# A change to a kernel

A Trainium2 kernel in Tile. Each change is traced through the code before it is run; then its result is given, and at the end why.

## The inputs

From the reference program:

~~~python
D_MODEL = 1024
BATCH = 1
SEQ = 256
DEPTH = 2
GRID_W = 64
CTX_LEN = 256
HEAD_DIM = 64
N_BRANCH = 4
BRANCH_W = 512
Q_BLOCK = 128
ROPE_BASE = 10000.0
EPS = 1e-6
NEG = -1e30
WIN_HEADS = 8
WIN_KV_HEADS = 2
WIN_RADIUS = 128
WIN_BLOCK = 128
DIF_HEADS = 4
DIF_QK_DIM = 64
DIF_V_DIM = 128
NAT_HEADS = 8
NAT_WIN_ROWS = 8
NAT_WIN_COLS = 16
MLA_HEADS = 8
MLA_NOPE = 64
MLA_ROPE = 32
MLA_V = 64
MLA_Q_LORA = 256
MLA_KV_LORA = 128
N_EXPERTS = 16
N_GROUPS = 4
TOP_K = 2
D_EXPERT = 512
MOE_BLOCK = 256
IN_SIZES = (WIN_HEADS * HEAD_DIM, WIN_KV_HEADS * HEAD_DIM, WIN_KV_HEADS * HEAD_DIM,
            DIF_HEADS * 2 * DIF_QK_DIM, DIF_HEADS * 2 * DIF_QK_DIM, DIF_HEADS * DIF_V_DIM,
            NAT_HEADS * HEAD_DIM, NAT_HEADS * HEAD_DIM, NAT_HEADS * HEAD_DIM,
            MLA_Q_LORA, MLA_KV_LORA + MLA_ROPE, N_BRANCH * D_MODEL)
D_IN = sum(IN_SIZES)
kernel_name = 'hybrid_gated_mixers_grouped_moe_diffusion_block'
~~~

The reference program's inputs, by name, type and shape:

~~~text
x: float32 [1, 256, 1024]
c: float32 [1, 1024]
ctx: float32 [1, 256, 1024]
c_ctx: float32 [1024]
ada_w: float32 [2, 1024, 6144]
ada_b: float32 [2, 6144]
norm1_g: float32 [2, 1024]
norm2_g: float32 [2, 1024]
w_in: float32 [2, 1024, 8352]
win_q_norm: float32 [2, 64]
win_k_norm: float32 [2, 64]
win_sink: float32 [2, 8]
dif_q_norm: float32 [2, 64]
dif_k_norm: float32 [2, 64]
dif_lambda: float32 [2, 4, 64]
dif_subln: float32 [2, 128]
nat_q_norm: float32 [2, 64]
nat_k_norm: float32 [2, 64]
nat_rpb: float32 [2, 8, 15, 31]
mla_q_a_norm: float32 [2, 256]
mla_wq_b: float32 [2, 256, 768]
mla_kv_a_norm: float32 [2, 128]
mla_wkv_b: float32 [2, 128, 1024]
mla_q_norm: float32 [2, 96]
mla_k_norm: float32 [2, 96]
w_branch: float32 [2, 4, 512, 1024]
w_out: float32 [2, 1024, 1024]
router_w: float32 [1024, 16]
router_b: float32 [16]
moe_w1: float32 [2, 16, 1024, 512]
moe_w3: float32 [2, 16, 1024, 512]
moe_w2: float32 [2, 16, 512, 1024]
~~~

## The kernel

This version passes the check below. Parts that the changes do not touch are left out, as marked.

~~~python
import math
from contextlib import ExitStack
import numpy as np
import concourse.bass as bass
import concourse.tile as tile
from concourse import mybir
from concourse._compat import with_exitstack
F32 = mybir.dt.float32
F32R = mybir.dt.float32r
BF16 = mybir.dt.bfloat16
I32 = mybir.dt.int32
AF = mybir.ActivationFunctionType
OP = mybir.AluOpType
# ... lines 14 to 16 left out
P = 128
D = 1024
KT = D // P
# ... lines 20 to 79 left out
class Stream:
# ... lines 81 to 87 left out
    def add(self, loads, kts, w, split=True):
# ... lines 89 to 96 left out
    def issue(self):
        while self.nd < min(len(self.pieces), self.lim) and (self.live < self.cap or self.spare):
# ... lines 99 to 101 left out
            pc["own"] = self.live < self.cap
            if pc["own"]:
# ... lines 104 to 106 left out
                tiles = self.spare.pop(0)
            pc["raw"] = tiles
            n = min(k * w, self.width // len(tiles))
            for (p0, p1, s) in pc["loads"]:
                for c in range(0, k * w, n):
                    t = tiles[c // n][p0:p1]
                    if n >= w:
                        self.nc.sync.dma_start(t[:, :n].rearrange("p (k w) -> p k w", w=w), s[:, c // w:(c + n) // w])
                    else:
                        self.nc.sync.dma_start(t[:, :n], s[:, c // w, c % w:c % w + n])
            self.nd += 1
    def _split(self, upto):
        while self.ns <= min(upto, len(self.sub) - 1):
            i, k = self.sub[self.ns]
            if i >= min(self.lim, self.slim):
                return
            pc = self.pieces[i]
            self.issue()
            if pc["raw"] is None:
                return
            w, g = pc["w"], pc["g"]
            n = self.width // len(pc["raw"])
            raw = pc["raw"][k * w // n][:, k * w % n:k * w % n + g * w]
            hi = self.pool.tile([P, 512], F32R, name="whi", tag="whi", bufs=BUFS["whi"])
            lo = self.pool.tile([P, 512], F32R, name="wlo", tag="wlo", bufs=BUFS["whi"])
            self.hlb(hi[:, :g * w], lo[:, :g * w], raw, self.ns)
            for q in range(g):
                pc["hl"][k + q] = (hi[:, q * w:(q + 1) * w], lo[:, q * w:(q + 1) * w])
            pc["left"] -= g
            if pc["left"] == 0 and pc["own"]:
                self.live -= 1
            self.ns += 1
    def hl(self, i, k, ahead=True):
        pc = self.pieces[i]
        s = pc["s0"] + k // pc["g"]
        self._split(s)
        if ahead:
            self._split(s + BUFS["whi"] - 1)
        self.issue()
        return pc["hl"][k]
    def raw(self, i):
        self.issue()
        return self.pieces[i]["raw"][0]
    def done(self, i):
        self.live -= 1
SP2, SP4 = 0, 1
ADA_ORDER = ((1, 0), (0, 1), (0, 2), (1, 1), (1, 2))
NC = 2
ADA_AT = {"S1": (1, 3, 12, 1), "S2": (2, 2, 20, 1)}
BUFS = {"whi": 4, "b8": 7, "t4": 10, "t2": 12, "qp": 8, "yh": 2}
@with_exitstack
def kernel_body(ctx: ExitStack, tc: tile.TileContext, a, out, dbg=None, depth=L):
    nc = tc.nc
    dbg = dbg or {}
    ctx.enter_context(tc.manual_schedule(engines={mybir.EngineType.SP}))
    gp = ctx.enter_context(tc.tile_pool(name="gp", bufs=1))
    psp = ctx.enter_context(tc.tile_pool(name="psp", bufs=1, space=PSUM))
    dr = ctx.enter_context(tc.tile_pool(name="dr", bufs=1, space=DRAM))
    mm = nc.tensor.matmul
    tp = nc.tensor.transpose
    act = nc.scalar.activation
    V = nc.vector
    G = nc.gpsimd
    def mark(name):
        if "mark" in dbg:
            dbg["mark"](nc, name)
    def acc(name="acc"):
        return psp.tile([P, 512], F32, name=name, tag="acc", bufs=4)
    def psS(i):
        return psp.tile([P, 512], F32, name=f"S{i}", tag=f"S{i}", bufs=1)
    def psT():
        return psp.tile([P, 512], F32, name="T", tag="T", bufs=2)
    def b8(name="b8"):
        return gp.tile([P, 2048], F32, name=name, tag="b8", bufs=BUFS["b8"])
    def b8r(name):
        return gp.tile([P, 2048], F32R, name=name, tag="b8", bufs=BUFS["b8"])
    def t4(name="t4"):
        return gp.tile([P, 1024], F32, name=name, tag="t4", bufs=BUFS["t4"])
    def t2(name="t2"):
        return gp.tile([P, 512], F32, name=name, tag="t2", bufs=BUFS["t2"])
    def t2r(name):
        return gp.tile([P, 512], F32R, name=name, tag="t2", bufs=BUFS["t2"])
    def small(n=8):
        return gp.tile([P, n], F32, name="sml", tag=f"sml{n}", bufs=16)
    def r2(lo):
        t = "yl" if lo else "yh"
        return gp.tile([P, 512], F32R, name=t, tag=t, bufs=BUFS["yh"])
    def pmul(o, i, s, s2=1.0):
        G.tensor_scalar(o, i, s, s2, op0=OP.mult, op1=OP.mult)
    QX = V.tensor_copy
    ev = [0]
# ... lines 198 to 203 left out
    def parts(hi, lo, src):
        act(hi, src, AF.Copy)
        V.tensor_tensor(lo, src, hi, op=OP.subtract)
    def transposes(src, kts):
        pt = psT()
# ... lines 209 to 211 left out
    def mm3(o, s, whl, start, stop):
        mm(o, s[0], whl[0], start=start, stop=False)
        mm(o, s[0], whl[1], start=False, stop=False)
        mm(o, s[1], whl[0], start=False, stop=stop)
# ... lines 216 to 221 left out
    cc = gp.tile([P, 2, KT], F32, name="cc")
    nc.sync.dma_start(cc[:, 0], a["c"].rearrange("o (p k) -> p (o k)", p=P))
    nc.sync.dma_start(cc[:, 1], a["c_ctx"].rearrange("(p k) -> p k", p=P))
    ws = Stream(nc, gp, "t4", 3, 1024, lambda hi, lo, raw, n: parts(hi, lo, raw))
# ... lines 226 to 240 left out
    AB = [[gp.tile([P, 2, KT], F32, name=f"A{l}"), gp.tile([P, 2, KT], F32, name=f"B{l}")] for l in range(L)]
    AB2 = [[gp.tile([P, 2, KT], F32, name=f"A2{l}"), gp.tile([P, 2, KT], F32, name=f"B2{l}")] for l in range(L)]
    ada_ids, IDS, E_IDS = {}, [dict() for _ in range(L)], {}
    def plan_ada(l, r):
        v = a["ada_w"][l].rearrange("(p k) n -> p k n", p=P)
        ada_ids[l, r] = [wa.add([(0, P, v[:, kt:kt + 1, r * 2048:(r + 1) * 2048])], 1, 2048, split=False) for kt in range(KT)]
    def plan_ada0():
        v = a["ada_w"][0].rearrange("(p k) n -> p k n", p=P)
        for c in range(4):
            for o in (D, 0):
                wa.add([(0, P, v[:, :, o + c * 256:o + (c + 1) * 256])], KT, 256, split=False)
    def plan_in0():
        for key in ("wkv", "wq"):
            IDS[0][key] = []
        for k0 in range(0, KT, 2):
# ... lines 256 to 261 left out
    def plan_in(l, key, c0, w):
        ids = IDS[l].setdefault(key, [])
        kts = 2 if w > 256 else 4
        for k0 in range(0, KT, kts):
# ... lines 266 to 268 left out
    def plan_branch(l, n, j):
        ids = IDS[l].setdefault(("b", n, j), [])
        wb = a["w_branch"][l][n]
        cs = slice(j * 512, j * 512 + 512)
        for k0 in range(0, 4, 2):
            if n == 0:
                loads = [(0, 64, wb[k0 * 64:(k0 + 2) * 64, cs].rearrange("(k p) n -> p k n", p=64)),
                         (64, 128, wb[256 + k0 * 64:256 + (k0 + 2) * 64, cs].rearrange("(k p) n -> p k n", p=64))]
            else:
                loads = [(0, P, wb[k0 * P:(k0 + 2) * P, cs].rearrange("(k p) n -> p k n", p=P))]
# ... lines 279 to 284 left out
    def plan_out(l):
        for p in range(NT[l] // 2):
            for j in range(2):
                ids = IDS[l]["o", p, j] = []
                for k0 in range(0, KT, 2):
                    i = ws.add([(0, P, a["w_out"][l][k0 * P:(k0 + 2) * P, j * 512:(j + 1) * 512].rearrange("(k p) n -> p k n", p=P))], 2, 512)
                    ids += [(i, 0), (i, 1)]
    def plan_expert(l, e, which):
        ids = E_IDS.setdefault((l, e, which), [])
        if which < 2:
            w = a["moe_w1"] if which == 0 else a["moe_w3"]
            for k0 in range(0, KT, 4):
# ... lines 297 to 333 left out
    def run_main(steps, extra=(), hold=0, within=0):
# ... lines 335 to 337 left out
        for i, s in enumerate(steps):
# ... lines 339 to 350 left out
            for _ in range(k):
# ... lines 352 to 362 left out
    cst32 = gp.tile([P, KT, 32], F32, name="cs32")
    V.memset(cst32, 0.0)
    csil = gp.tile([P, 2, KT], F32, name="csil")
# ... lines 366 to 381 left out
    def ada_round(l, r, final=None, bank=None, nxt=None):
        st = {}
        def step(kt):
# ... lines 385 to 392 left out
            for g in range(4):
                mm(st["pm"][32 * g:32 * g + 32, :], cst32[:, kt, :], raw[:, g * 512:(g + 1) * 512],
                   start=kt == 0, stop=kt == KT - 1, tile_position=(0, 32 * g))
            wa.done(ada_ids[l, r][kt])
            wa.issue()
            if kt == KT - 1:
                ms = t2("modsb")
                V.tensor_tensor(ms, st["pm"], st["ab"], op=OP.add)
                if r == 2:
                    V.scalar_tensor_tensor(ms[0:64], ms[0:64], 1.0, st["n2"][0:64], op0=OP.add, op1=OP.mult)
                if final is not None:
                    final(ms)
                for s in range(2 if r else 0):
                    nc.scalar.dma_start(modd[l][s, r * 2048:(r + 1) * 2048].rearrange("(g n) -> g n", g=4), ms[s:P:32, :])
        return [lambda kt=kt: step(kt) for kt in range(KT)]
# ... lines 408 to 413 left out
        pt = psT()
# ... lines 415 to 417 left out
    def ada0(c):
        pm = psT()
        for h in range(2):
            raw = wa.raw(2 * c + h)
            for kt in range(KT):
# ... lines 423 to 427 left out
        ms = t2("modsb")
        V.tensor_copy(ms, pm)
        pt = transposes(ms, range(4))
        r = small()
        V.tensor_reduce(r.rearrange("p (s b) -> p b s", s=2), pt.rearrange("p (b g w) -> p b w g", b=4, g=4)[:, :, 0:2], axis=AX.X, op=OP.add)
        ks = slice(2 * c, 2 * c + 2)
        def bs(v):
            return v[:, None, ks].to_broadcast([P, 2, 2])
# ... lines 436 to 438 left out
        V.tensor_tensor(A_[:, :, ks], rv[:, :, 0], bs(dT[:, 8:16]), op=OP.add)
        V.tensor_tensor(B_[:, :, ks], rv[:, :, 1], bs(dT[:, 0:8]), op=OP.add)
    def make_AB(l):
        def final(ms):
            pt = transposes(ms, range(4))
# ... lines 444 to 449 left out
    def make_AB2(l, r):
        def final(ms):
            pt = transposes(ms, range(4))
# ... lines 453 to 459 left out
    def rstd_of(ss, n, scale):
        r = small()[:, :n]
        G.tensor_scalar(r, ss, scale, EPS, op0=OP.mult, op1=OP.add)
        G.tensor_tensor(r, r, nhalf[:, :n], op=OP.pow)
        return r
    def new_hT():
        return [gp.tile([P, KT, 512], F32R, name="hT", tag=f"hT{i}") for i in range(2)]
# ... lines 467 to 512 left out
    def attention_layer(l, T, hT):
# ... lines 514 to 520 left out
        def proj_steps(key, w, tiles, evac_):
            accs = {}
            idl = ids[key]
            def step(n):
                whl = ws.hl(*idl[n])
                for t in tiles:
                    if n == 0:
                        accs[t] = acc()
                    tok = slice(t * P, (t + 1) * P)
                    mm3(accs[t][:, :w], (hT[0][:, n, tok], hT[1][:, n, tok]), whl, n == 0, n == KT - 1)
                    if n == KT - 1:
                        evac_(t, accs[t])
            return [lambda n=n: step(n) for n in range(KT)]
# ... lines 534 to 566 left out
        def qk_post(nats, tiles, H, gname, dst, lo=None):
# ... lines 568 to 571 left out
            def p2(t):
# ... lines 573 to 577 left out
                else:
                    for i in range(2):
                        r, x = slice(i * 64, i * 64 + 64), slice(64 - i * 64, 128 - i * 64)
# ... lines 581 to 610 left out
        def std_slots(operands, vsel, yT, pairs, sink=False, bias=None, mask=False):
            units = [(pi, t) for pi in pairs for t in QT]
            P_, PT = {}, {}
            def scores(pi, t):
                tok = slice(t * P, (t + 1) * P)
                k0, nk = (0, 512) if t < 2 else (256, 256)
                prods = operands(pi, tok, slice(k0, k0 + nk))
# ... lines 618 to 625 left out
            def trans(pi, t):
                n = 4 if t < 2 else 2
                if t % 2 == 0:
                    PT[pi, t // 2] = [t4("pT") for _ in range(2)]
# ... lines 630 to 654 left out
        def dif_slots(operands, Vt, yT):
# ... lines 656 to 658 left out
            def scores(h, t):
                tok = slice(t * P, (t + 1) * P)
                k0, nk = (0, 512) if t < 2 else (256, 256)
                pts, nm = softmax2(operands(h, tok, slice(k0, k0 + nk)), nk)
# ... lines 663 to 710 left out
        def heads(q, k):
            qs, ql, rows = [qp() for _ in range(2)], qp(), [slice(i * 64, (i + 1) * 64) for i in range(2)]
# ... lines 713 to 719 left out
        def stage_win():
# ... lines 721 to 725 left out
                    w["V"] = gp.tile([P, 512], F32, name="wV", tag="wV").rearrange("p (t n) -> p t n", t=4)
# ... lines 727 to 729 left out
                V.tensor_copy(w["V"][:, t, :], ps[:, P:2 * P])
                if t == 3:
                    posts.extend(qk_post({t: nats["wk", t] for t in AT}, AT, 2, "wkn", *w["kT"]))
            def kv(t):
                ps = acc()
                tok = slice(t * P, (t + 1) * P)
                for n in range(KT):
                    mm3(ps[:, :256], (hT[0][:, n, tok], hT[1][:, n, tok]), ws.hl(*idl[n], ahead=t == 3), n == 0, n == KT - 1)
# ... lines 738 to 746 left out
            def slots():
                def ops(pi, tok, ks):
                    return heads(w["qT"].rearrange("p (b n) -> p b n", b=4)[:, pi, tok], [v[:, ks] for v in w["kT"]])
                return std_slots(ops, lambda b, pi, i: w["V"][:, b, i * 64:(i + 1) * 64], y_of(0), range(4), sink=True, mask=True)
            return steps, slots
        def stage_qkv(pre, gq, gk, br):
# ... lines 753 to 758 left out
            def ev_k(t, ps):
                nat_evac(pre + "k")(t, ps)
                if t == AT[-1]:
                    w["kT"] = [b8r(pre + "kT") for _ in range(2)]
# ... lines 763 to 768 left out
            def ops(pi, tok, ks):
                return heads(w["qT"].rearrange("p (b n) -> p b n", b=4)[:, pi, tok],
                             [v.rearrange("p (b n) -> p b n", b=4)[:, pi, ks] for v in w["kT"]])
# ... lines 772 to 793 left out
        def stage_mla():
# ... lines 795 to 823 left out
            def lora_items(hf):
# ... lines 825 to 838 left out
                def k1(t):
                    if "V" not in w:
                        w["V"] = b8("mV").rearrange("p (t n) -> p t n", t=4)
                    if K[hf] is None:
                        K[hf] = [b8r("mkT").rearrange("p (h n) -> p h n", h=4) for _ in range(2)]
                    ps = psT()
                    mm(ps, w["aT"][:, 2, t * P:(t + 1) * P], w["wkv"][:, hf * 512:hf * 512 + 512], start=True, stop=True)
                    n = t2("nat")
                    nv = n[:, :384].rearrange("p (h d) -> p h d", h=4)
                    pv = ps.rearrange("p (h d) -> p h d", h=4)
                    act(nv[:, :, 0:64], pv[:, :, 0:64], AF.Copy)
                    V.tensor_copy(w["V"][:, t, hf * 256:(hf + 1) * 256].rearrange("p (h d) -> p h d", h=4), pv[:, :, 64:128])
                    G.tensor_scalar(nv[:, :, 64:96], w["kr"][:, t, None, :].to_broadcast([P, 4, 32]), 1.0, 1.0, op0=OP.mult, op1=OP.mult)
                    nats["mk", hf, t] = n
                    ct, stt = tab("mkn", t)
                    norm_heads(nv, 4, 96, ct, stt, 64)
                def tr(key, dst, t):
                    pt = psT()
                    for h in range(4):
                        tp(pt[0:96, h * P:(h + 1) * P], nats[key, hf, t][:, h * 96:(h + 1) * 96], ident)
                    src = pt[0:96, :].rearrange("p (h n) -> p h n", h=4)
                    if key == "mk":
                        parts(*[v[0:96, :, t * P:(t + 1) * P] for v in dst[hf]], src)
                    else:
                        evac(dst[hf][0:96, :, t * P:(t + 1) * P], src)
                return [load] + lagged([lambda t=t: k1(t) for t in AT] + [lambda t=t: q1(t) for t in QT],
                              [lambda t=t: tr("mk", K, t) for t in AT] + [lambda t=t: tr("mq", Q, t) for t in QT])
            def slots(hf):
                def ops(pi, tok, ks):
                    h0 = 2 * pi % 4
                    r = []
                    for i in range(2):
                        q, k = Q[hf][0:96, h0 + i, tok], [v[0:96, h0 + i, ks] for v in K[hf]]
                        hi, lo = (qp()[0:96] for _ in range(2))
                        act(hi, q, AF.Copy)
                        G.tensor_tensor(lo, q, hi, op=OP.subtract)
                        r.append([(i, hi, k[0], True, False), (i, hi, k[1], False, False), (i, lo, k[0], False, True)])
                    return r
                return std_slots(ops, lambda b, pi, i: w["V"][:, b, (2 * pi + i) * 64:(2 * pi + i + 1) * 64], y_of(3), range(2 * hf, 2 * hf + 2))
            return steps, lora_items, slots
        def merge_steps(n):
            steps = []
            for j in range(2):
# ... lines 882 to 888 stand in the diff
                    parts(ysp[k][0][:, :ntok], ysp[k][1][:, :ntok], y[n][:, k, :ntok])
                def then(f, k, ysplit=ysplit):
                    f()
                    ysplit(k)
                gs[-2] = lambda f=gs[-2], then=then: then(f, 0)
                gs[-1] = lambda f=gs[-1], then=then: then(f, 1)
                steps += gs
                def b_step(k, j=j, Gt=Gt, ysp=ysp, accs=accs, ysplit=ysplit):
                    whl = ws.hl(*ids["b", n, j][k])
                    for t in QT:
                        if k == 0:
                            accs[t] = acc()
                        tok = slice(t * P, (t + 1) * P)
                        mm3(accs[t], (ysp[k][0][:, tok], ysp[k][1][:, tok]), whl, k == 0, k == 3)
                        if k == 3:
                            if t not in mtile:
# ... lines 905 to 913 stand in the diff
                steps += [lambda k=k, b_step=b_step: b_step(k) for k in range(4)]
            return steps
        return stage_win, stage_qkv, stage_mla, merge_steps, mtile
    mark("ada0")
    xts = []
    for t in range(4):
        xt = t4("xt")
        s = a["x"] if t < 2 else a["ctx"]
        nc.sync.dma_start(xt, s[(t % 2) * P:(t % 2 + 1) * P, :])
        xts.append(xt)
    for n, q in ((2, 2), (4, 3)):
        wa.lim, ws.lim = n, q
        wa.issue()
        ws.issue()
    wa.lim, ws.lim = KT, 1 << 30
    wa.issue()
    xnT = [b8("xnT").rearrange("p (k n) -> p k n", k=4) for _ in range(2)]
    for t in range(4):
        xn = t4("xn")
        ss = small()
        act(xn, xts[t], AF.Square, accum_out=ss[:, 0:1])
        r = rstd_of(ss[:, 0:1], 1, 1.0 / D)
        V.tensor_scalar(xn, xts[t], r, None, op0=OP.mult)
        for half in range(2):
            pt = transposes(xn, range(half * 4, half * 4 + 4))
            evac(xnT[half][:, :, t * P:(t + 1) * P], pt.rearrange("p (k n) -> p k n", k=4))
    load_dT()
    hT = new_hT()
    def h0(kt):
        hf = t2("hf")
        x_ = xnT[kt // 4][:, kt % 4]
        A_, B_ = AB[0]
        V.tensor_scalar(hf[:, 0:256], x_[:, 0:256], A_[:, 0, kt:kt + 1], B_[:, 0, kt:kt + 1], op0=OP.mult, op1=OP.add)
        act(hf[:, 256:512], x_[:, 256:512], AF.Identity, scale=A_[:, 1, kt:kt + 1], bias=B_[:, 1, kt:kt + 1])
        parts(hT[0][:, kt], hT[1][:, kt], hf)
    def steps0(ev_kv, ev_q):
        pq = [acc() for _ in range(4)]
        pk = [psS(i) for i in range(2)]
        def products(kt):
            for key, ps, w in (("wkv", [pk[t // 2][:, (t % 2) * 256:(t % 2) * 256 + 256] for t in range(4)], 256), ("wq", pq, 512)):
                whl = ws.hl(*IDS[0][key][kt])
                for t in range(4):
                    tok = slice(t * P, (t + 1) * P)
                    first, end = (t % 2 == 0, t % 2 == 1) if w == 256 else (True, True)
                    mm3(ps[t], (hT[0][:, kt, tok], hT[1][:, kt, tok]), whl, first and kt == 0, end and kt == KT - 1)
                    if kt == KT - 1 and (w == 512 or end):
# ... lines 960 to 975 left out
    rw = gp.tile([P, KT, NE], F32, name="rw")
# ... lines 977 to 984 left out
    for l in range(depth):
        last = l == depth - 1
        nT = NT[l]
        QT = list(range(nT))
        ns = 1 if last else 2
# ... lines 990 to 1000 left out
        wa.cap = 0 if last else 5
# ... lines 1002 to 1008 left out
        if not last:
            wa.cap = 3
        if last:
# ... lines 1012 to 1019 left out
        def side_mla():
            for hf in range(2):
                side.extend(lora(hf))
                side.append(lambda hf=hf: side.__setitem__(slice(0, 0), u_mla(hf)))
        mark(f"S2 mwin,pmla|adif {l}")
        if last:
# ... lines 1026 to 1035 left out
        if last:
# ... lines 1037 to 1051 left out
        if last:
# ... lines 1053 to 1060 left out
        if not last:
# ... lines 1062 to 1064 left out
        run_main(merge_steps(2))
        mark(f"mT {l}")
        hT = new_hT()
        for half in range(2):
            for t in QT:
                pt = transposes(mt[t], range(half * 4, half * 4 + 4))
                o = [hT[i][:, half * 4:half * 4 + 4, t * P:(t + 1) * P] for i in range(2)]
                parts(o[0], o[1], pt.rearrange("p (k n) -> p k n", k=4))
        mark(f"wout {l}")
        def rt(shape, name, dt=F32):
            return gp.tile([P] + shape, dt, name=name, tag=name)
        def bc(s, c0, name):
            g = t4(name)
            nc.sync.dma_start(g, bass.AP(tensor=modd[l].tensor, offset=modd[l].offset + s * 6 * D + c0, ap=[[0, P], [1, D]]))
            return g
        wm.cap = 7
        wm.issue()
        ws.cap = 2
        xt = {}
        for t in QT:
            xt[t] = t4("xt")
            s = ((a["x"] if t < 2 else a["ctx"])[(t % 2) * P:(t % 2 + 1) * P, :]) if l == 0 else xd[t * P:(t + 1) * P, :]
            nc.sync.dma_start(xt[t], s)
        g1 = [bc(s, 2 * D, "g1") for s in range(ns)]
        rwA = rt([KT, 2, NE], "rwA")
        lb = rt([2, NE], "lb")
        wk = t2("wk")
        wv, ls = wk[:, 0:2 * KT * NE].rearrange("p (s k e) -> p s k e", s=2, k=KT), wk[:, 2 * KT * NE:2 * KT * NE + 2 * NE]
        for s in range(2):
            V.tensor_tensor(rwA[:, :, s], rw, AB2[l][0][:, s, :, None].to_broadcast([P, KT, NE]), op=OP.mult)
            G.tensor_tensor(wv[:, s], rw, AB2[l][1][:, s, :, None].to_broadcast([P, KT, NE]), op=OP.mult)
        V.tensor_reduce(ls, wv.rearrange("p s k e -> p s e k"), axis=AX.X, op=OP.add)
        pt = psT()
        mm(pt[:, 0:2 * NE], C("one").to_broadcast([P, P]), ls, start=True, stop=True)
        V.tensor_copy(lb, pt[:, :2 * NE].rearrange("p (s e) -> p s e", s=2))
        lgp = {}
        lg = rt([nT, NE], "lg")
        rr, hp, sss = {}, {}, {}
        def finish(t, j, ps):
            s = t // 2
            if j == 0:
                sss[t] = small()
# ... lines 1107 to 1113 stand in the diff
            if t not in lgp:
                lgp[t] = psS(t % 2)
            pt = transposes(xt[t], range(j * 4, j * 4 + 4))
            xT = t2("xT")
            act(xT, pt, AF.Copy)
            for g in range(4):
                mm(lgp[t][32 * g:32 * g + 32, 0:P], rwA[:, j * 4 + g].rearrange("p s e -> p (s e)"), xT[:, g * P:(g + 1) * P],
                   start=j == 0, stop=j == 1, tile_position=(0, 32 * g))
            if j == 1:
                rr[t] = ss[:, 4:5]
                G.tensor_tensor(rr[t], ss[:, 3:4], nhalf[:, 0:1], op=OP.pow)
                us, u = t2("us")[:, 0:P], lgp[t][:, P:P + NE]
                evac(us, lgp[t][:, 0:P])
                mm(u, us, C("sel")[:, s * NE:(s + 1) * NE], start=True, stop=True)
                V.scalar_tensor_tensor(lg[:, t], u, rr[t], lb[:, s], op0=OP.mult, op1=OP.add)
        def second_norm(t):
            if last:
                hp[t] = [tuple(gp.tile([P, 512], F32R, name="hp", tag="t2", bufs=BUFS["t2"]) for _ in range(2)) for _ in range(2)]
                for half in range(2):
                    x_ = xt[t][:, half * 512:half * 512 + 512]
                    act(hp[t][half][0], x_, AF.Copy, scale=rr[t])
                    V.scalar_tensor_tensor(hp[t][half][1], x_, rr[t], hp[t][half][0], op0=OP.mult, op1=OP.subtract)
                return
            h2 = t4("h2")
            for half in range(2):
                hs = slice(half * 512, half * 512 + 512)
                V.scalar_tensor_tensor(h2[:, hs], xt[t][:, hs], rr[t], A2[t // 2][:, hs], op0=OP.mult, op1=OP.mult)
                (V if t == 2 else G).tensor_tensor(h2[:, hs], h2[:, hs], B2[t // 2][:, hs], op=OP.add)
            nc.scalar.dma_start(h2d[l][t * P:(t + 1) * P, :], h2)
        def hpk(t, k, i):
            return hp[t][k // 4][i][:, (k % 4) * P:(k % 4 + 1) * P]
        A2, B2 = {}, {}
        np_ = nT // 2
        def products(p, j):
            ps = [acc() for _ in range(2)]
            def step(k):
                whl = ws.hl(*IDS[l]["o", p, j][k])
                for i in range(2):
                    tok = slice((2 * p + i) * P, (2 * p + i + 1) * P)
                    mm3(ps[i], (hT[0][:, k, tok], hT[1][:, k, tok]), whl, k == 0, k == KT - 1)
            return [lambda k=k: step(k) for k in range(KT)], [lambda i=i: finish(2 * p + i, j, ps[i]) for i in range(2)]
        todo = []
        for p in range(nT // 2):
            for j in range(2):
# ... lines 1158 to 1163 left out
                if j == 1:
                    def norms(p=p):
                        A2[p], B2[p] = bc(p % ns, 4 * D, "A2"), bc(p % ns, 3 * D, "B2")
                    if p == 0:
                        todo += ([] if last else [norms]) + [lambda t=t: second_norm(t) for t in QT[:np_]]
# ... lines 1169 to 1172 left out
        if not last:
            w2 = gp.tile([P, 4096], F32, name="w2", tag="hT1")
            wm.spare = [[w2[:, 0:2048]], [w2[:, 2048:4096]]] + [[t2("w2") for _ in range(4)] for _ in range(SP2)] + [[t4("w2") for _ in range(2)] for _ in range(SP4)]
# ... lines 1176 to 1184 left out
            n = 0
            for k in range(2):
                Rk = R[:, k, :nT * P].rearrange("p (t s) -> p t s", t=nT)
                V.tensor_tensor(Rk, iota[:, None, :].to_broadcast([P, nT, P]), r[:, k, :, None].to_broadcast([P, nT, P]), op=OP.is_equal)
                for t in range(nT):
                    mm(lp[:, 0:c * NE], Rk[:, t], src[:, k, t], start=n == 0, stop=n == 2 * nT - 1)
                    n += 1
            return lp
        def wlist(blk, wl):
            lp = to_slots(blk, mvw, 3)
            V.tensor_reduce(wl, lp[:, 0:3 * NE].rearrange("p (c e) -> p e c", c=3), axis=AX.X, op=OP.add)
        def lists(blk, gi, si):
            lp = to_slots(blk, mv, 3)
            pg = (1, 2) if nT == 4 else (0, 1)
            ps = (1, 0) if nT == 4 else (0, 2)
            pc = rt([NE], "pc")
            V.tensor_scalar(pc, lp[:, pg[0] * NE:pg[0] * NE + NE], NOROW, None, op0=OP.add)
            for o, c in ((gi, pg[1]), (si, ps[1])):
                V.tensor_tensor(o, pc, lp[:, c * NE:(c + 1) * NE], op=OP.add)
        def gather(g, ix):
            G.indirect_dma_start(out=g, out_offset=None, in_=h2d[l], in_offset=bass.IndirectOffsetOnAxis(ap=ix, axis=0),
                                 bounds_check=nT * P - 1, oob_is_err=False)
        def scatter(yt, ix):
            G.indirect_dma_start(out=fd[l], out_offset=bass.IndirectOffsetOnAxis(ap=ix, axis=0), in_=yt, in_offset=None,
                                 bounds_check=2 * nT * P - 1, oob_is_err=False)
        def x_parts(g, slot, xe):
            s = slice(slot * P, (slot + 1) * P)
            ks = [slice(half * 4, half * 4 + 4) for half in range(2)]
            x_halves(g, [[v[:, k, s] for v in xe[:2]] for k in ks])
        def x_halves(g, dst, hf=None):
            for half in range(2):
                pt = transposes(g, range(half * 4, half * 4 + 4))
                if hf is not None:
                    for k in range(4):
                        kt = half * 4 + k
                        V.tensor_scalar(hf[:, k * P:(k + 1) * P], pt[:, k * P:(k + 1) * P], AB2[l][0][:, 0, kt:kt + 1], AB2[l][1][:, 0, kt:kt + 1], op0=OP.mult, op1=OP.add)
                    pt = hf
                parts(*dst[half], pt.rearrange("p (k n) -> p k n", k=4))
        def act_in(h1, h3, w):
            s1 = t2("s1")
            act(s1, h1, AF.Silu)
            V.scalar_tensor_tensor(s1, s1, w, h3, op0=OP.mult, op1=OP.mult)
# ... lines 1227 to 1235 stand in the diff
            act(yt[:, 512:1024], py[1], AF.Copy)
            return yt
        fs = {}
        def load_f(t):
            f = b8("yg").rearrange("p (k n) -> p k n", k=2)
            nc.sync.dma_start(f, fd[l].rearrange("(k t p) n -> t p k n", k=2, p=P)[t])
            for j in range(2):
                cs = slice(j * 512, (j + 1) * 512)
                G.tensor_tensor(f[:, 0, cs], f[:, 0, cs], f[:, 1, cs], op=OP.add)
            fs[t] = f[:, 0]
        def y_parts(py):
            r = []
            for j in range(2):
                hi, lo = (gp.tile([P, 512], F32R, name="yp", tag="t2", bufs=BUFS["t2"]) for _ in range(2))
                y = py[j]
                if last:
                    y = t2("yg")
                    V.tensor_tensor(y, py[j], g2[0][:, j * 512:(j + 1) * 512], op=OP.mult)
                parts(hi, lo, y)
                r.append((hi, lo))
            return r
        def combine(t, terms, js=range(2)):
            for j in js:
                ps = acc("f")
                n = 2 * len(terms)
                i = 0
                for oht, yp in terms:
                    for q in range(2):
                        mm(ps, oht[:, t * P:(t + 1) * P], yp[j][q], start=i == 0, stop=i == n - 1)
                        i += 1
                cs = slice(j * 512, (j + 1) * 512)
                if t in fs:
                    tmp = fs[t][:, cs]
                    V.tensor_tensor(tmp, ps, tmp, op=OP.add)
                    (G if j else V).tensor_tensor(tmp, tmp, g2[t // 2][:, cs], op=OP.mult)
                else:
                    tmp = ps
                V.tensor_tensor(xt[t][:, cs], xt[t][:, cs], tmp, op=OP.add)
        g2 = [bc(0, 5 * D, "g2")] if last else []
        def overflow():
            nblk = -(-nT * P // CAP)
            if nblk > 1:
# ... lines 1278 to 1284 stand in the diff
                        hf = t2("hf")
                        for t in range(2 * nT):
                            nc.sync.dma_start(fd[l][t * P:(t + 1) * P, :], xg)
                        for t in QT:
                            V.tensor_scalar(raw, xt[t], rr[t], None, op0=OP.mult)
                            nc.sync.dma_start(h2d[l][t * P:(t + 1) * P, :], raw)
                    ix_, sx_, wx_ = rt([NE], "oidx", I32), rt([NE], "osdx", I32), rt([NE], "owl")
                    for blk in range(1, nblk):
                        with tc.If(mxr > blk * CAP):
                            lists(blk, ix_, sx_)
                            wlist(blk, wx_)
                            nc.sync.dma_start(lsw[l].rearrange("e p -> p e"), wx_)
                            nc.sync.dma_start(lst[l][0:NE, :].rearrange("e p -> p e"), ix_)
                            nc.sync.dma_start(lst[l][NE:2 * NE, :].rearrange("e p -> p e"), sx_)
                            with tc.For_i(0, NE, 1) as e:
                                overflow_expert(nc, a, l, e, lst[l], lsw[l], rt, raw, xg, at, gather, scatter, lambda g, dst: x_halves(g, dst, hf), xo, act_in, a_parts, y_out,
                                                r2, parts, mm3, acc, psS)
                    if last:
                        for t in QT:
                            for k, f in enumerate((xg, raw)):
                                nc.sync.dma_start(f, fd[l].rearrange("(k t p) n -> k t p n", k=2, p=P)[k][t])
                            V.tensor_tensor(xg, xg, raw, op=OP.add)
                            V.tensor_tensor(xg, xg, g2[t // 2], op=OP.mult)
                            V.tensor_tensor(xt[t], xt[t], xg, op=OP.add)
        mark(f"route {l}")
        sc = rt([nT, NE], "sc")
        act(sc, lg, AF.Sigmoid)
        if last:
            for t in QT[np_:]:
                second_norm(t)
        bi = rt([nT * 4, 7], "bi")
        G.memset(bi[:, :, 4:7], -3e38)
        V.tensor_tensor(bi.rearrange("p (t g) u -> p t g u", t=nT)[:, :, :, 0:4], sc.rearrange("p t (g u) -> p t g u", g=4),
                        rbt.rearrange("p (g u) -> p g u", g=4)[:, None].to_broadcast([P, nT, 4, 4]), op=OP.add)
        def diag(v, step, n, m):
            return bass.AP(tensor=v.tensor, offset=v.offset, ap=[list(v.ap[0]), list(v.ap[1]), [step, n], [1, m]])
        wk = t2("wk")
        pr = wk[:, 0:nT * 36].rearrange("p (t i d) -> p t i d", i=3, d=3)
        V.tensor_tensor(pr, bi[:, :, 0:3, None].to_broadcast([P, nT * 4, 3, 3]), diag(bi[:, :, 1:4], 1, 3, 3), op=OP.add)
        g4 = rt([2, nT * 4], "g4")
        V.tensor_reduce(g4[:, 0], pr.rearrange("p t i d -> p t (i d)"), axis=AX.X, op=OP.max)
        gb = t2("gb")[:, 0:nT * 84].rearrange("p (t d w) -> p t d w", d=3, w=7)
        G.memset(gb[:, :, :, 0:3], 0.0)
# ... lines 1328 to 1332 left out
        V.tensor_reduce(cn, df, axis=AX.X, op=OP.add)
# ... lines 1334 to 1342 left out
        V.tensor_tensor(eqg, eqg, encg, op=OP.mult)
# ... lines 1344 to 1346 left out
        if last:
            xe = new_hT()
        else:
            xt2 = gp.tile([P, KT, 2, 2 * P], F32R, name="xe", tag="hT0")
            xe = xt2[:, :, 0], xt2[:, :, 1]
# ... lines 1352 to 1366 left out
        if last:
# ... lines 1368 to 1379 left out
        if not last:
            for t in QT[np_:]:
                second_norm(t)
        if last:
            for k in range(KT):
# ... lines 1385 to 1390 left out
                if k % 2:
                    act(hf, pt, AF.Identity, scale=A_, bias=B_)
                else:
                    V.tensor_scalar(hf, pt, A_, B_, op0=OP.mult, op1=OP.add)
                act(xe[0][:, k], hf, AF.Copy)
                (V if k % 2 else G).tensor_tensor(xe[1][:, k], hf, xe[0][:, k], op=OP.subtract)
# ... lines 1397 to 1403 left out
        if not last:
# ... lines 1405 to 1420 left out
        if not last:
# ... lines 1422 to 1426 left out
                    o = gp.tile([P, per, w], F32R, name=name, tag="t2", bufs=BUFS["t2"])
# ... lines 1428 to 1435 left out
            xgs = [t4("xg") for _ in range(2)]
            for g in xgs:
                G.memset(g, 0.0)
        if not last:
# ... lines 1440 to 1443 left out
        V.tensor_tensor(wd, sc, M, op=OP.mult)
# ... lines 1445 to 1447 left out
        if not last or nT * P > CAP:
# ... lines 1449 to 1469 left out
        if not last:
            overflow()
            x_parts(xgs[0], 0, xe)
# ... lines 1473 to 1479 left out
        for i in range(NE + 1):
            if i == 1 and last:
                overflow()
            if i < NE:
                s = slice((i % 2) * P, (i % 2 + 1) * P) if not last else slice((i // 4) * P, (i // 4 + 1) * P)
                h13 = [acc("h1"), acc("h3")]
                for which in range(2):
                    if which and i == 0 and last:
                        group_tables()
                    for k, (pi, kk) in enumerate(E_IDS[l, i, which]):
                        whl = wm.hl(pi, kk)
                        mm3(h13[which], (xe[0][:, k, s], xe[1][:, k, s]), whl, k == 0, k == KT - 1)
                        if which == 0 and k == 1 and i >= 1:
                            aT[i - 1] = a_parts(s1s[i - 1])
                        if which == 0 and k == 4:
                            while late:
                                late.pop(0)()
                        if which == 0 and k == 4 and i + 1 < NE and not last:
                            x_parts(xgs[(i + 1) % 2], (i + 1) % 2, xe)
                            if i + 3 < NE:
                                gather(xgs[(i + 1) % 2], idx[:, i + 3:i + 4])
                s1s[i] = act_in(h13[0], h13[1], wsl[:, i:i + 1])
            else:
                aT[i - 1] = a_parts(s1s[i - 1])
            if i >= 1:
                e = i - 1
                first, end = (e % 4 == 0, e % 4 == 3) if last else (True, True)
                if first:
                    py = [psS(0), psS(1)]
                for k in range(4):
                    for j in range(2):
                        mm3(py[j], (aT[e][0][:, k], aT[e][1][:, k]), wm.hl(*E_IDS[l, e, 2][k][j]), first and k == 0, end and k == 3)
                if last:
# ... lines 1513 to 1535 left out
        if not last:
            for t in QT[:2]:
                load_f(t)
        ws.lim = ws.slim = 1 << 30
        ws.cap = 3
        ws.issue()
        if not last:
            for t in QT[2:]:
                load_f(t)
        if not last:
            wa.cap = 0
        mark(f"combine {l}")
        if not last:
            hT = new_hT()
        if last:
            for j in range(2):
                for t in QT:
                    (nc.sync if t % 2 else nc.scalar).dma_start(out[t * P:(t + 1) * P, j * 512:(j + 1) * 512], xt[t][:, j * 512:(j + 1) * 512])
            break
        for t in QT:
            combine(t, terms)
            nc.sync.dma_start(xd[t * P:(t + 1) * P, :], xt[t])
            s = t // 2
            A_, B_ = AB[l + 1]
            xn = t4("xn")
            ss = small()
            act(xn, xt[t], AF.Square, accum_out=ss[:, 0:1])
            act(xn, xt[t], AF.Copy, scale=rstd_of(ss[:, 0:1], 1, 1.0 / D))
            for half in range(2):
                pt = transposes(xn, range(half * 4, half * 4 + 4))
                hf = t2("hf")
                for k in range(4):
                    kt = half * 4 + k
                    o, i_ = hf[:, k * P:(k + 1) * P], pt[:, k * P:(k + 1) * P]
                    if k != 3:
                        act(o, i_, AF.Identity, scale=A_[:, s, kt:kt + 1], bias=B_[:, s, kt:kt + 1])
                    else:
                        V.tensor_scalar(o, i_, A_[:, s, kt:kt + 1], B_[:, s, kt:kt + 1], op0=OP.mult, op1=OP.add)
                ks = slice(half * 4, half * 4 + 4)
                parts(hT[0][:, ks, t * P:(t + 1) * P], hT[1][:, ks, t * P:(t + 1) * P], hf.rearrange("p (k n) -> p k n", k=4))
def overflow_expert(nc, a, l, e, lst, lsw, rt, raw, xg, at, gather, scatter, x_halves, xo, act_in, a_parts, y_out, r2, parts, mm3, acc, psS):
    ix = rt([2], "ix", I32)
    nc.sync.dma_start(ix[:, 0:1], lst[bass.ds(e, 1), :].rearrange("o p -> p o"))
    nc.sync.dma_start(ix[:, 1:2], lst[bass.ds(e + NE, 1), :].rearrange("o p -> p o"))
# ... lines 1580 to 1587 stand in the diff
            nc.sync.dma_start(raw.rearrange("p (k n) -> p k n", k=n),
                              w[l][bass.ds(e, 1), k0 * n * P:(k0 + 1) * n * P, :].rearrange("o (k p) n -> p (o k) n", p=P))
            for q in range(2):
                hi, lo = r2(0), r2(1)
                parts(hi, lo, raw[:, q * 512:(q + 1) * 512])
                yield hi, lo
# ... lines 1594 to 1600 stand in the diff
        k, j = i // 2, i % 2
        mm3(py[j], (aT[0][:, k], aT[1][:, k]), whl, k == 0, k == 3)
    scatter(y_out(py, xg), ix[:, 1:2])
_DIRECT = ['x', 'c', 'ctx', 'c_ctx', 'ada_w', 'ada_b', 'norm1_g', 'norm2_g', 'w_in', 'dif_lambda', 'mla_wq_b', 'mla_wkv_b',
           'w_branch', 'w_out', 'router_w', 'moe_w1', 'moe_w3', 'moe_w2']
def layout(inputs):
    f = {k: np.ascontiguousarray(np.asarray(inputs[k])) for k in inputs}
    arrays = {k: f[k] for k in _DIRECT}
    arrays['x'] = f['x'].reshape(256, D)
    arrays['ctx'] = f['ctx'].reshape(256, D)
    src = dict(wqn='win_q_norm', wkn='win_k_norm', dqn='dif_q_norm', dkn='dif_k_norm', nqn='nat_q_norm', nkn='nat_k_norm',
               mqn='mla_q_norm', mkn='mla_k_norm', mqa='mla_q_a_norm', mkva='mla_kv_a_norm', sub='dif_subln',
               sink='win_sink')
    rows = []
    for l in range(L):
        rows.append(np.concatenate([f['router_b'] if n == 'rb' else f[src[n]][l].reshape(-1) for n, _ in SM]))
    arrays['smalls'] = np.ascontiguousarray(np.stack(rows))
    col = np.arange(64)
    d_col = np.clip(col[None, :] - col[:, None] + 15, 0, 30)
    arrays['nat_bias'] = np.ascontiguousarray(f['nat_rpb'][:, :, :, d_col].transpose(0, 1, 3, 2, 4))
    arrays['consts'] = shape_constants()
    return arrays
def kernel(**inputs):
    import concourse.bacc as _bacc
    import concourse.tile as _tile
    from concourse import mybir as _mybir
    from concourse.bass_utils import run_bass_kernel_spmd as _run
    nc = _bacc.Bacc("TRN2", target_bir_lowering=False, num_devices=1)
    arrays, args = {}, {}
    for name, v in layout(inputs).items():
        arrays[f"in_{name}_dram"] = v
        args[name] = nc.dram_tensor(f"in_{name}_dram", v.shape, _mybir.dt.from_np(v.dtype), kind="ExternalInput").ap()
    out = nc.dram_tensor("out_0_dram", (256, D), _mybir.dt.float32, kind="ExternalOutput").ap()
    with _tile.TileContext(nc, schedule_with_timeline_sim=True) as tc:
        kernel_body(tc, args, out)
    r = _run(nc, [arrays], core_ids=[0])
    return r.results[0]["out_0_dram"].reshape(1, 256, D)
~~~

## The check

Each version is built for the chip and then run in the instruction-level simulator with its race detector on. The run must end, and the outputs must be finite and agree with the reference within bounds. A version can fail by a data race, a semaphore race, a deadlock, NaN or inf, wrong values, a read of memory that it has not written, or a refusal by the build. The simulator fills memory that was never written with NaN and refuses most reads of bytes that still belong to an earlier tile. Tile gives a tile its slot at its first write; tiles of one tag take their slots in the order in which the code first writes them, while other ready work may be reordered; a deadlock over slots is found when the kernel is built.

## Change 1, to the kernel above

~~~diff
--- before.py
+++ after.py
@@ -882,7 +882,7 @@
                 Gt, ysp, accs = {}, {}, {}
                 def ev_g(t, ps, Gt=Gt):
                     Gt[t] = t2("gt")
-                    act(Gt[t], ps, AF.Sigmoid)
+                    act(Gt[t], ps, AF.Tanh, scale=0.5)
                 gs = proj_steps(("g", n, j), 512, QT, ev_g)
                 def ysplit(k, ysp=ysp):
                     ysp[k] = (r2(0), r2(1))
@@ -905,9 +905,9 @@
                                 mtile[t] = t4("m")
                             ms = mtile[t][:, j * 512:(j + 1) * 512]
                             if n == 0:
-                                V.tensor_tensor(ms, accs[t], Gt[t], op=OP.mult)
+                                V.scalar_tensor_tensor(ms, Gt[t], 1.0, accs[t], op0=OP.add, op1=OP.mult)
                             else:
-                                V.tensor_tensor(Gt[t], accs[t], Gt[t], op=OP.mult)
+                                V.scalar_tensor_tensor(Gt[t], Gt[t], 1.0, accs[t], op0=OP.add, op1=OP.mult)
                                 (V if n == 2 and j == 1 else G).tensor_tensor(ms, ms, Gt[t], op=OP.add)
                     if k + 2 < 4:
                         ysplit(k + 2)
@@ -1107,7 +1107,7 @@
             ss = sss[t]
             tmp, sq = t2("tmp"), t2("sq")
             cs = slice(j * 512, (j + 1) * 512)
-            V.tensor_tensor(tmp, ps, g1[s][:, cs], op=OP.mult)
+            V.scalar_tensor_tensor(tmp, ps, 0.5, g1[s][:, cs], op0=OP.mult, op1=OP.mult)
             V.tensor_tensor(xt[t][:, cs], xt[t][:, cs], tmp, op=OP.add)
             act(sq, xt[t][:, cs], AF.Square, accum_out=ss[:, j:j + 1])
             G.tensor_scalar(ss[:, 2 + j:3 + j], ss[:, j:j + 1], 1.0 / D, ss[:, 2:3] if j else EPS, op0=OP.mult, op1=OP.add)
@@ -1227,9 +1227,9 @@
             return s1
         def a_parts(s1, own=None):
             pt = transposes(s1, range(4))
-            ah, al = own or (r2(0), r2(1))
-            parts(ah, al, pt)
-            return ah.rearrange("p (k n) -> p k n", k=4), al.rearrange("p (k n) -> p k n", k=4)
+            own = own or [v.rearrange("p (k n) -> p k n", k=4) for v in (r2(0), r2(1))]
+            parts(own[0], own[1], pt.rearrange("p (k n) -> p k n", k=4))
+            return own
         def y_out(py, yt=None):
             yt = yt or t4("yt")
             act(yt[:, 0:512], py[0], AF.Copy)
@@ -1278,7 +1278,11 @@
                 mxr = nc.values_load(mxi[0:1, 0:1], min_val=0, max_val=nT * P)
                 with tc.If(mxr > CAP):
                     xg, raw = t4("xg"), t4("raw")
-                    at, xo = [t2r("at") for _ in range(2)], [[t2r("xo") for _ in range(2)] for _ in range(2)]
+                    ks = [slice(half * 4, half * 4 + 4) for half in range(2)]
+                    if last:
+                        at, *xo = [[t2r("xo").rearrange("p (k n) -> p k n", k=4) for _ in range(2)] for _ in range(3)]
+                    else:
+                        at, xo = [xe[0][:, k, P:2 * P] for k in ks], [[v[:, k, 0:P] for v in xe] for k in ks]
                     G.memset(xg, 0.0)
                     hf = None
                     if last:
@@ -1580,8 +1584,7 @@
     wl = rt([1], "owe")
     nc.sync.dma_start(wl, lsw[bass.ds(e, 1), :].rearrange("o p -> p o"))
     gather(xg, ix[:, 0:1])
-    xe = [[v.rearrange("p (k n) -> p k n", k=4) for v in h] for h in xo]
-    x_halves(xg, xe)
+    x_halves(xg, xo)
     def weights(w, rows):
         n = 1024 // rows
         for k0 in range(0, w.shape[2] * w.shape[3] // (P * 1024)):
@@ -1594,7 +1597,7 @@
     h13 = [acc("h1"), acc("h3")]
     for which in range(2):
         for k, whl in enumerate(weights(a["moe_w1"] if which == 0 else a["moe_w3"], 512)):
-            mm3(h13[which], (xe[k // 4][0][:, k % 4], xe[k // 4][1][:, k % 4]), whl, k == 0, k == KT - 1)
+            mm3(h13[which], (xo[k // 4][0][:, k % 4], xo[k // 4][1][:, k % 4]), whl, k == 0, k == KT - 1)
     aT = a_parts(act_in(h13[0], h13[1], wl), at)
     py = [psS(0), psS(1)]
     for i, whl in enumerate(weights(a["moe_w2"], 1024)):
~~~

### Trace

1. Hunks in order.
 - H1: gate evacuation `act(Gt[t], ps, AF.Tanh, scale=0.5)` into a t2 tile from an acc bank.
 - H2: both gate products become `scalar_tensor_tensor(..., Gt[t], 1.0, accs[t], add, mult)`.
 - H3: `finish` multiplies the w_out product by 0.5 and g1.
 - H4: `a_parts` takes or builds 3-D views, [P, 4, 128], and returns them.
 - H5: in `overflow`, the last layer keeps six t2 tiles; the other layer takes `at` and `xo` from the xe tile (tag hT0).
 - H6 and H7: `overflow_expert` drops its local `xe` and uses `xo` directly.

2. H1 with H2, arithmetic. Sigmoid(x) equals 0.5·(1 + tanh(x/2)). ACTIVATE computes func(scale·in + bias), so Gt = tanh(x/2). For n = 0, ms = (Gt + 1)·acc, which is twice the old value. For n > 0, Gt becomes (Gt + 1)·acc and is added by `tensor_tensor(ms, ms, Gt[t], op=OP.add)`. Every branch carries the same factor 2, so mt = 2·m with no mixed terms.

3. Who consumes mt? The printed reader is `pt = transposes(mt[t], ...)` followed by `parts` into hT, then `products(p, j)` into ps[i], and finally `finish(2 * p + i, j, ps[i])`. The path is linear: transpose, hi/lo split, three matmuls. In `finish`, `tmp = ps * 0.5 * g1`, then xt += tmp. For j = 0 and j = 1, for every t, the same line runs, in both layers. The factor is removed exactly once. No printed line reads mtile elsewhere; some lines of the layer's body are left out.

4. Operand legality. In H2 in0 is Gt (SBUF) and in1 is accs (PSUM); in H3 in0 is ps (PSUM) and in1 is g1 (SBUF). The Trainium skill's page "PSUM — Partial Sum Buffer" allows a VectorE instruction at most one tensor input from PSUM, and each has one. Outputs are fp32 in SBUF. In the n > 0 form the output is Gt itself, same pattern as the input, elementwise, as before; two sources exclude the 2-port halves order. GpSimd still sees only SBUF operands.

5. Is accuracy endangered? For strongly negative gates 1 + tanh cancels, leaving an absolute error near 1e-7 in a gate bounded by 1. The skill's ScalarE page gives tanh a budget of 4 ULP. The result feeds a residual sum, so the error stays at fp32 rounding size. A router choice could change only on a near tie of that size. Tanh needs its table set, and the build places a load before an activation that needs one, so this costs time only.

6. H4. With own=None the tuple `(r2(0), r2(1))` is built first: yh, then yl, same order as before. The tiles are [P, 512] F32R, viewed as [P, 4, 128]. `parts(own[0], own[1], pt.rearrange(...))` has three equal shapes. Main loop, i = 1: `aT[0] = a_parts(s1s[0])`, then `aT[e][0][:, k]` is [P, 128] for k = 0..3, same bytes as before. i = 8 and i = 16 (the else arm) take the same path. Slots of yh are two each, with unchanged lifetimes. Returning a list instead of a tuple changes nothing for indexing.

7. H5, last layer. The right side is three lists of two views; `at, *xo` gives at = [hi, lo] and xo = [[hi, lo], [hi, lo]]. That is six t2 tiles, as before, F32R through `t2r`. `x_halves(xg, xo)` with hf unpacks `parts(*dst[half], ...)` to hi, lo, src: [P, 4, 128] each. The old code made the same views one level down. The slot demand of t2 is equal.

8. H5, other layer: shapes. xt2 is [P, 8, 2, 256] and xe = (xt2[:, :, 0], xt2[:, :, 1]), each [P, 8, 256]. at = [xe[0][:, 0:4, 128:256], xe[0][:, 4:8, 128:256]], each [P, 4, 128]. xo[half] = [xe[0][:, ks, 0:128], xe[1][:, ks, 0:128]]. Do at and xo overlap? Both touch xe[0], but at takes columns 128..255 and xo columns 0..127. The at pair splits by k range, so its hi and lo are disjoint too. All dtypes are F32R. Partition steps stay in dim 0 and later steps stay in the row.

9. One overflow expert by hand. Gather fills xg, `x_halves` writes xo[0] and then xo[1]; together they cover k = 0..7, hi and lo. `mm3(h13[which], (xo[k // 4][0][:, k % 4], xo[k // 4][1][:, k % 4]), ...)`: k = 0 reads xe[0][:, 0, 0:128], k = 5 reads xo[1] index 1, which is kt 5, and k = 7 is kt 7. a_parts writes at[0] and at[1]; `aT[0][:, k]` for k = 0..3 reads xe[0] kt k and `aT[1][:, k]` reads kt 4 + k, both columns 128..255, written just before. The second trip overwrites xo after the matmuls of the first; that is a WAR on a tracked tile with the loop barrier between.

10. Is live data in xe destroyed? The call is `if not last: overflow()` followed by `x_parts(xgs[0], 0, xe)`. Slot 0 is written after overflow for expert 0. Slot 1 is written by `x_parts(xgs[(i + 1) % 2], (i + 1) % 2, xe)` at i = 0, k = 4, before expert 1 reads it. So nothing useful stands in xe during overflow, and every byte is rewritten before its later read. The gathered xgs are separate t4 tiles. The name `xe` is bound before the call, and `ks` inside overflow is a fresh local.

11. Slot question: xe's first write now sits in a For_i inside two Ifs, and the tile outlives them. Can the hT0 slot be missing there? The earlier hT[0] is last read in the w_out `products`, whose results reach the routing count that `values_load` reads, so its readers lie ahead. w2 takes hT1, a different tag. Does a tile first written under an If survive it elsewhere? `ix_` and `sx_` are made outside `tc.If(mxr > blk * CAP)`, written first at blk = 1 and again in the If of blk = 2. So that form already exists in this code, as do at and xo first written inside the loop. If the branch is not taken, `x_parts` writes before any matmul reads.

12. H6 and H7 names: `xe` no longer occurs in the printed part of `overflow_expert`, and `xo` is its parameter. The hf lambda takes `(g, dst)` and matches `x_halves(xg, xo)`. PSUM tags are unchanged: acc h1 and h3, S0 and S1.

13. Weighing. No fault followed from the printed lines. The riskiest new access is overflow scratch inside xe; it closes with `x_parts(xgs[0], 0, xe)` placed after `overflow()` and the disjoint columns 0:P and P:2P. The residual risk is how the builder treats xe's slot when its first write is conditional, and a consumer of mtile in an unseen line. The forecast is a pass.

Verdict before the run: it passes the check (chance of passing: 86 in 100).

### Result

The version passed the check.

## Why change 1 passed

A near version deadlocked:

~~~text
DeadlockException: Deadlock detected!
Tile whi_9355 (needed by I-9357, InstActivation from kernel.py::228) is waiting for a slot of tag 'whi' (without tag= or offset=, a tile's tag is its name) of pool 'gp' (bufs=4); all of that tag's slots are held by whi_8358, whi_8362, whi_8366, whi_8370.
Tile R_8513 (needed by I-8502, BassTileConditionalBlock from kernel.py::1279) is waiting for a slot of tag 't2' of pool 'gp' (bufs=12); only 4 of that tag's slots are held (by w2_8344, w2_8345, w2_8346, w2_8347), but this control-flow block can't start until as many are free as its body uses.
[cut]
~~~

From that version to this one:

~~~diff
--- before.py
+++ after.py
@@ -150,5 +150,5 @@
     def done(self, i):
         self.live -= 1
-SP2, SP4 = 1, 1
+SP2, SP4 = 0, 1
 ADA_ORDER = ((1, 0), (0, 1), (0, 2), (1, 1), (1, 2))
 NC = 2
~~~

The near version, which differs only in `SP2`, broke over slots. In the layer that is not last, `overflow()` opens `tc.If(mxr > CAP)`, and the message gives the rule: the block "can't start until as many are free as its body uses". The near version has `SP2` = 1, so `wm.spare` holds four `t2("w2")` tiles, w2_8344 to w2_8347. That leaves 12 − 4 = 8 slots, and the block waits for more (R_8513). The spares are likely expert weights, read only by the expert loop that follows `overflow()`. Likely whi_9355 waits because the four held `whi` tiles also feed matmuls behind the block.

With `SP2, SP4 = 0, 1` no w2 tile takes a t2 slot, and the block can start. The change also keeps six t2 tiles out of that body: `at, xo = [xe[0][:, k, P:2 * P] for k in ks], [[v[:, k, 0:P] for v in xe] for k in ks]`. The kernel before the change has those six in the body, also with `SP2` = 0, and passes, so the block starts with them too.

That reuse of xe is sound by the code: `at` takes columns 128 to 255 and `xo` 0 to 127, and `x_parts(xgs[0], 0, xe)` follows `overflow()`. The gate factor 2 from `AF.Tanh` is removed once by the 0.5 in `finish`.

On a chip. No chip run of this version is shown, and a pass in the simulator leaves that open.

The trace in hindsight. The forecast was right. Steps 2, 3, 8 and 10 carry it: one factor of 2 removed once, disjoint xe columns, and xe rewritten before its later reads. The t2 room for the If in the layer that is not last was never counted; step 7 counts t2 only for the last layer, and step 11 looks at w2 only under hT1. Step 11 rests on a guess: `ix_` and `sx_` are made inside the outer If, so they do not show a tile outliving it as xe does, and "blk = 2" needs CAP, which is not printed. The pass settles for the builder the doubt over xe's first write under an If. Step 3's doubt about an unseen reader of mtile is settled only as far as the check's bounds.

To carry over. When a change alters the tiles used inside a `tc.If` body, or tiles held across it, count per tag the slots held at its start against those its body uses, since the message shows that the whole block waits for them.
